# A change to a kernel

A Trainium2 kernel in raw Bass. Each change is traced through the code before it is run; then its result is given, and at the end why.

## The inputs

From the reference program:

~~~python
D_MODEL = 2048
BATCH = 1
SEQ = 512
DEPTH = 1
DEC_BATCH = 8
DEC_SEQ = 8
PAST_LEN = 2048
PAGE_SIZE = 128
MIX_WIDTH = D_MODEL
ATTN_WIDTH = MIX_WIDTH // 2
CONV_DIM = MIX_WIDTH - ATTN_WIDTH
HEAD_DIM = 64
N_HEADS = ATTN_WIDTH // HEAD_DIM
KV_HEADS = 4
Q_PER_KV = N_HEADS // KV_HEADS
KV_WIDTH = KV_HEADS * HEAD_DIM
N_BRANCH = 3
BLOCK = 64
N_SEL = 16
WINDOW = 512
CONV_W = 3
D_FF = 4 * D_MODEL
ALPHA = (2.0 * DEPTH) ** 0.25
BETA = (8.0 * DEPTH) ** -0.25
LN_EPS = 1e-5
Q_BLOCK = 32
NEG = -1e30
FORCED_SCORE = 1e9
PROJ_SPLITS = (ATTN_WIDTH, 2 * KV_WIDTH, 2 * KV_WIDTH, 2 * KV_WIDTH, N_HEADS * N_BRANCH, CONV_DIM, CONV_DIM, CONV_DIM)
PROJ_WIDTH = sum(PROJ_SPLITS)
kernel_name = 'nsa_shortconv_hymba_deepnorm_step'
_drawn_inputs = setup_inputs
def setup_inputs(seed: int = 0) -> dict:
    key = jax.random.key(seed)
    ks = jax.random.split(key, 20)
    nrm = jax.random.normal
    f32 = jnp.float32
    n_pages = PAST_LEN // PAGE_SIZE
    n_pool = (DEC_BATCH * n_pages * 5) // 4
    win_buf = min(WINDOW, PAST_LEN)
    page_table = jax.random.permutation(ks[6], n_pool)[:DEC_BATCH * n_pages].reshape(DEC_BATCH, n_pages).astype(jnp.int32)
    return {
        'x_prompt': nrm(ks[0], (BATCH, SEQ, D_MODEL), f32),
        'x_sample': nrm(ks[1], (DEC_BATCH, DEC_SEQ, D_MODEL), f32),
        'cache_cmp': nrm(ks[2], (DEPTH, n_pool, PAGE_SIZE, 2, KV_HEADS, HEAD_DIM), f32),
        'cache_slc': nrm(ks[3], (DEPTH, n_pool, PAGE_SIZE, 2, KV_HEADS, HEAD_DIM), f32),
        'cache_win': nrm(ks[4], (DEPTH, DEC_BATCH, win_buf, 2, KV_HEADS, HEAD_DIM), f32),
        'state_conv': nrm(ks[5], (DEPTH, DEC_BATCH, CONV_W - 1, CONV_DIM), f32),
        'page_table': page_table,
        'w_in': nrm(ks[7], (DEPTH, D_MODEL, PROJ_WIDTH), f32) * D_MODEL ** -0.5,
        'w_cmp_k': (1.0 + 0.1 * nrm(ks[8], (DEPTH, BLOCK, HEAD_DIM), f32)) / BLOCK,
        'w_cmp_v': (1.0 + 0.1 * nrm(ks[9], (DEPTH, BLOCK, HEAD_DIM), f32)) / BLOCK,
        'conv_w': nrm(ks[10], (DEPTH, CONV_W, CONV_DIM), f32) * CONV_W ** -0.5,
        'w_out': nrm(ks[11], (DEPTH, MIX_WIDTH, D_MODEL), f32) * (MIX_WIDTH ** -0.5 * BETA),
        'ln1_g': 1.0 + 0.02 * nrm(ks[12], (DEPTH, D_MODEL), f32),
        'ln1_b': 0.02 * nrm(ks[13], (DEPTH, D_MODEL), f32),
        'w_mlp1': nrm(ks[14], (DEPTH, D_MODEL, D_FF), f32) * D_MODEL ** -0.5,
        'w_mlp2': nrm(ks[15], (DEPTH, D_FF, D_MODEL), f32) * (D_FF ** -0.5 * BETA),
        'ln2_g': 1.0 + 0.02 * nrm(ks[16], (DEPTH, D_MODEL), f32),
        'ln2_b': 0.02 * nrm(ks[17], (DEPTH, D_MODEL), f32),
    }
def setup_inputs(seed=0):
    import zlib
    import numpy as np
    out = dict(_drawn_inputs(seed))
    spreads = {}
    factors = {'cache_cmp': 6.808,
     'cache_slc': 5.639,
     'w_cmp_k': 8.0,
     'w_cmp_v': 8.0,
     'ln1_g': 2.784,
     'ln1_b': 2.677,
     'ln2_g': 2.906,
     'ln2_b': 2.826}
    for name, (base, spread) in spreads.items():
        noise = np.random.default_rng([zlib.crc32(name.encode()), seed]).standard_normal(out[name].shape)
        drawn = base * np.exp(spread * noise) if base else spread * noise
        out[name] = jnp.asarray(drawn.astype(out[name].dtype))
    for name, factor in factors.items():
        out[name] = (out[name] * factor).astype(out[name].dtype)
    return out
~~~

## The kernel

This version passes the check below. Parts that the changes do not touch are left out, as marked.

~~~python
from contextlib import ExitStack
import numpy as np
import concourse.bass as bass
from concourse import mybir
ALU = mybir.AluOpType
ACT = mybir.ActivationFunctionType
AX = mybir.AxisListType
F32 = mybir.dt.float32
F32R = mybir.dt.float32r
I32 = mybir.dt.int32
U32 = mybir.dt.uint32
P = 128
D = 2048
TP = 512
NB, TS = 8, 8
TN = NB * TS
T = TP + TN
# ... lines 18 to 21 left out
PAST = PAGE * NPAGE
WIN = 512
HD = 64
G, R = 4, 4
BLK = 64
NBLK = PAST // BLK
PBLK = TP // BLK
# ... lines 29 to 33 left out
NEG = -1e30
SCALE = HD ** -0.5
ALPHA = 2.0 ** 0.25
KT = D // P
PT_TOK = TP // P
C_Q, C_KV, C_G, C_XIN = 0, 1024, 2560, 2608
C_BG, C_CG = C_XIN + CONV, C_XIN + 2 * CONV
NG = 3 * G * R
NKV = 12
KV_CMP, KV_SLC, KV_WIN = 0, 4, 8
# ... lines 44 to 46 left out
S_Q = S_CONV + 3 * NCONV
S_KV = S_Q + 8
S_OUT = S_KV + NKV
# ... lines 50 to 68 left out
        self.eng, self.sem, self.n, self.loop = eng, sem, 0, 0
# ... lines 70 to 73 left out
    def wait(self):
        self.eng.wait_ge(self.sem, self.loop + self.n)
# ... lines 76 to 86 left out
def build(nc, x_prompt, x_sample, cache_cmp, cache_slc, cache_win, state_conv, page_table, w_in, w_cmp_k,
# ... lines 88 to 91 left out
    with ctx:
        def sem(name):
            return ctx.enter_context(nc.semaphore(name))
        base = -(-nc.sbuf_base // 64) * 64
        W0 = base
        A0 = W0 + 6 * 8192
        B0 = A0 + 2 * KT * T * 4
        C0 = B0 + (8 + NKV) * T * 4
        K0 = C0 + KT * T * 4
        fixed = [K0]
        def at(name, offset, shape, dt=F32):
            return nc.alloc_sbuf_tensor_at(name, shape, dt, offset=offset)
# ... lines 104 to 118 left out
        q_t = at("q_t", B0, [P, R, 2, T])
        kv_t = at("kv_t", B0 + 8 * T * 4, [P, NKV, T])
        mix = at("mix", C0, [P, KT, T])
        xin = at("xin", C0, [P, T])
# ... lines 123 to 135 stand in the diff
        grp_of = at("grp_of", W0 + 47136, [P, G])
        pair_of = at("pair_of", W0 + 47168, [P, 2 * R * 2])
        before = at("before", W0 + 47232, [P, TS])
        gn = at("gn", W0 + 47264, [P, PT_TOK, NG])
        gs = at("gs", W0 + 48032, [P, 3, NB])
# ... lines 141 to 144 left out
        X0 = W0 + 52288
        tri = at("tri", C0 + 4736, [P, P // TS, TS])
        gexp = at("gexp", C0 + 5248, [NG, 3, P])
# ... lines 148 to 171 stand in the diff
        pq = [at(f"pq{i}", X0 + 24576 + 2048 * i, [P, TP]) for i in range(2)]
        pst = [at(f"pst{i}", X0 + 28672 + 64 * i, [P, 3, 2]) for i in range(4)]
        NS_COLS = PAST + TS + WIN + TS
# ... lines 175 to 200 left out
        ident = const("ident", [P, P])
# ... lines 202 to 218 left out
        ps = ctx.enter_context(nc.psum_tensor("ps", [P, 8, 512], F32))
        def banks(a, n, cols):
            return ps[:, a:a + n, 0:cols]
        def flat(a, cols, rows=P):
            return ps[0:rows, a:a + 2, :].rearrange("p b c -> p (b c)")[:, 0:cols]
# ... lines 224 to 228 left out
        s_par = sem("s_par")
        s_x = [sem(f"s_x{t}") for t in range(PT_TOK + 1)]
        s_asked, s_wcmp, s_pt, s_idx = sem("s_asked"), sem("s_wcmp"), sem("s_pt"), sem("s_idx")
        s_const = sem("s_const")
        s_w = [sem(f"s_w{i}") for i in range(2)]
        s_hi, s_lo, s_gemm, s_acc = sem("s_hi"), sem("s_lo"), sem("s_gemm"), sem("s_acc")
        s_tr = sem("s_tr")
        s_pre = sem("s_pre")
        s_xhi, s_xlo, s_xsave, s_small = sem("s_xhi"), sem("s_xlo"), sem("s_xsave"), sem("s_small")
        s_gath = [sem(f"s_gath{i}") for i in range(2)]
        s_idx1, s_gfree, s_part, s_sel, s_cmpv = sem("s_idx1"), sem("s_gfree"), sem("s_part"), sem("s_sel"), sem("s_cmpv")
        s_gate = sem("s_gate")
# ... lines 241 to 246 stand in the diff
        s_sg = [sem(f"s_sg{i}") for i in range(4)]
        s_wb, s_vn = [sem(f"s_wb{i}") for i in range(2)], [sem(f"s_vn{i}") for i in range(2)]
        t_i, t_qb, t_kt, t_ke, t_qk, t_se, t_mx, t_ex, t_sc, t_pt, t_pe, t_pv, t_of = (sem(n) for n in
            ("t_i", "t_qb", "t_kt", "t_ke", "t_qk", "t_se", "t_mx", "t_ex", "t_sc", "t_pt", "t_pe", "t_pv", "t_of"))
        t_oc, t_ot = sem("t_oc"), sem("t_ot")
        s_mhi, s_mlo = sem("s_mhi"), sem("s_mlo")
        s_xr = [sem(f"s_xr{i}") for i in range(XR)]
        l_mean, l_sub, l_sq, l_acc, l_eps, l_sd, l_mul, l_aff, l_lo = (sem(n) for n in
            ("l_mean", "l_sub", "l_sq", "l_acc", "l_eps", "l_sd", "l_mul", "l_aff", "l_lo"))
        l_sum, l_rep, s_pick = sem("l_sum"), sem("l_rep"), sem("s_pick")
        f_rl, f_f, f_h, f_l = sem("f_rl"), sem("f_f"), sem("f_h"), sem("f_l")
        o_tr, o_cp = sem("o_tr"), [sem(f"o_cp{i}") for i in range(2)]
        s_dve, s_pool = sem("s_dve"), sem("s_pool")
        s_zlT, s_zlv, s_zout, s_out = sem("s_zlT"), sem("s_zlv"), sem("s_zout"), sem("s_out")
        block = ctx.enter_context(nc.Block())
        def times_cmp(v, m):
            rows = gath[v][:, :, m * G * HD:(m + 1) * G * HD].rearrange("p j (g d) -> p j g d", g=G)
# ... lines 264 to 391 left out
        def _(pool):
            pc = Chain(pool, s_pool)
# ... lines 394 to 423 left out
            def cmp_gather(i, v):
# ... lines 425 to 428 left out
                pool.sem_inc(s_asked, 1)
# ... lines 430 to 432 left out
            with pool.Fori(0, NGATH // 2) as i:
                for v in range(2):
                    cmp_gather(i, v)
# ... lines 436 to 442 stand in the diff
                                       base=0, pattern=[[-TS, P // TS], [0, TS]], channel_multiplier=1))
            for br in range(3):
                pc(nc.gpsimd.affine_select(out=gexp[:, br, :].rearrange("c (h t) -> c h t", t=TS),
# ... lines 446 to 450 left out
            pc.wait()
            pc(nc.gpsimd.affine_select(out=tri[:, :, :], in_=tri[:, :, :], compare_op=ALU.is_ge, fill=0.0,
                                       base=-1, pattern=[[TS, P // TS], [1, TS]], channel_multiplier=-1))
# ... lines 454 to 462 stand in the diff
            pc(nc.gpsimd.affine_select(out=causal[:, :], in_=causal[:, :], compare_op=ALU.is_ge, fill=NEG,
                                       base=TP - P, pattern=[[-1, 2 * TP - P]], channel_multiplier=1))
            pc.wait()
            pool.sem_inc(s_mask, 1)
            def seq_q(h, i):
                pool.wait_ge(t_qk, 6 * h + 6 + 12 * i)
                nc.gpsimd.tensor_copy(sq_[h][:, :, :], qbd[:, bass.ds(2 * i + h, 1), :, :].rearrange("p b a n -> p (b a) n")).then_inc(t_qb, 1)
            def seq_gather(h, i):
                for hh in range(2):
                    pool.wait_ge(t_pv, 6 * h + 2 * hh + 2 + 12 * i)
                    nc.gpsimd.tensor_copy(idx1[2 * h + hh][:, :], idx[:, bass.ds(4 * i + 2 * h + hh, 1)]).then_inc(t_i, 1)
                    pool.wait_ge(t_i, 2 * h + hh + 1 + 4 * i)
                    pool.sem_inc(s_asked, 1)
# ... lines 476 to 482 stand in the diff
            seq_q(0, 0)
            seq_q(1, 0)
# ... lines 485 to 489 left out
        def split_hi(act, s, pairs=0):
            act.wait_ge(s_w[s % 2], raw_in(s, pairs))
            act.wait_ge(s_gemm, s + 1 + 2 * pairs)
            nc.scalar.activation(w_hi[s % 2][:, :], w_raw[s % 2][:, :], ACT.Copy).then_inc(s_hi, 1)
        def split_lo(dve, s, pairs=0):
            dve.wait_ge(s_hi, s + 1 + 2 * pairs)
            nc.vector.tensor_tensor(w_lo[s % 2][:, :], w_raw[s % 2][:, :], w_hi[s % 2][:, :].bitcast(F32),
                                    ALU.subtract).then_inc(s_lo, 1)
        def acc(s):
            return banks(2 * (s % 2), 2, TH)
        def y_copy(eng, n):
            q, t = n // (PT_TOK + 1), n % (PT_TOK + 1)
            rows = P if t < PT_TOK else TN
# ... lines 503 to 509 left out
        def _(act):
# ... lines 511 to 516 left out
            for m in range(4):
                act.dma_start(w_rows[:, m * HD:(m + 1) * HD], (w_cmp_k, w_cmp_v)[m // 2][0]).then_inc(s_wr, 16)
            def x_high(t):
                n = P if t < PT_TOK else TN
                for q in range(4):
                    act.wait_ge(s_tr, 4 * t + q + 1)
                    src = ps[:, 4 * (t % 2) + q, :].rearrange("p (k c) -> p k c", c=P)[:, :, 0:n]
                    nc.scalar.activation(x_hi[:, 4 * q:4 * q + 4, t * P:t * P + n], src, ACT.Copy).then_inc(s_xhi, 1)
            for t in range(PT_TOK + 1):
                if t == PT_TOK - 1:
                    split_hi(act, S_GATE)
                x_high(t)
# ... lines 529 to 556 stand in the diff
                for br in range(2):
                    last = nc.scalar.activation(pS[u % 4][:, br, 0:n], pS[u % 4][:, br, 0:n], ACT.Exp,
                                                bias=st[:, 0, br:br + 1], scale=-1.0, accum_out=st[:, 1, br:br + 1])
                last.then_inc(s_ex, 1)
            def p_q(a, r):
                nc.scalar.activation(pq[a][:, :], q_t[:, bass.ds(r, 1), a, 0:TP].rearrange("p r t -> p (r t)"), ACT.Copy, scale=SCALE).then_inc(s_q, 1)
            def p_act(r, last):
                for u in range(16):
# ... lines 565 to 567 left out
                    nc.scalar.activation(pT[u % 3][:, 0:2 * nk, :].rearrange("p x q -> p (x q)"), flat(4, 2 * nk * P), ACT.Copy).then_inc(s_pe, 1)
                    if u + 2 < 16 or not last:
                        p_exp(u + 2, r)
                    if u in (7, 13) and not last:
# ... lines 572 to 578 stand in the diff
            p_exp(1, 0)
            with act.Fori(0, R - 1) as r:
                p_act(r, False)
            p_act(R - 1, True)
            def k_copy(h, i, c):
# ... lines 584 to 586 left out
                nc.scalar.activation(kT[kp][:, :, :], banks(2 * kp, 2, 512), ACT.Copy).then_inc(t_ke, 1)
# ... lines 588 to 593 left out
            def p_copy(h, i, g):
                act.wait_ge(t_pt, 12 + 6 * h + g + 1 + 12 * i)
                act.wait_ge(t_pv, 6 * h + g + 7 + 12 * i)
                bank = 5 + 2 * (g % 2)
# ... lines 598 to 681 left out
        def _(dve):
# ... lines 683 to 750 left out
            def conv_y(s, it, c):
# ... lines 752 to 761 left out
                dve.sem_inc(s_acc, 1)
            def compress(i, v):
# ... lines 764 to 772 left out
                fold_rows(v % 2, 1, part[v % 2][:, :].unsqueeze(1)).then_inc(s_part, 1)
                dve.wait_ge(s_part, v + 1 + 4 * i)
# ... lines 775 to 782 stand in the diff
                for u in range(6):
                    s, c = S_CONV + u, 2 * i + u // 3
# ... lines 785 to 797 left out
            def keep(dst, s, it):
                done(s, it)
                nc.vector.tensor_copy(dst.rearrange("p (h t) -> p h t", h=2), acc(s)).then_inc(s_acc, 1)
# ... lines 801 to 805 left out
            nc.vector.tensor_copy(zl_rows[:, :], flat(4, CONV, 2 + 2 * NB)).then_inc(s_zlv, 1)
            def keep_pair(i):
                for u in range(2):
                    keep(kv_t[:, bass.ds(2 * i + u, 1), :].rearrange("p r t -> p (r t)"), S_KV + u, 2 * i)
                    split_lo(dve, S_KV + u + 2, i)
            for m in range(2):
                keep_pair(m)
                dve.wait_ge(s_acc, 2 + S_KV + 2 * m + 2)
                rows = kv_t[:, KV_CMP + 2 * m:KV_CMP + 2 * m + 2, 0:TP].rearrange("p a (n l) -> p a n l", l=BLK)
                dc(nc.vector.tensor_tensor(tmp[:, :, :, :], rows, wt[:, m, :].unsqueeze(1).unsqueeze(1).broadcast_to([P, 2, PBLK, BLK]), ALU.mult))
# ... lines 816 to 916 stand in the diff
                dc.wait()
            each(lambda b, row: nc.vector.max(m8[:, b, :], row))
# ... lines 919 to 922 left out
            each(lambda b, row: nc.vector.match_replace(row, m5[:, b, :], row, -2.0))
            dc(nc.vector.tensor_scalar(mb[:, :, :], vals[:, :, 0:NBLK], -1.5, NEG, ALU.is_gt, ALU.mult))
# ... lines 925 to 938 stand in the diff
                st, n = pst[u % 4], (UNIT_TILE[u % 8] + 1) * P
                dve.wait_ge(s_qk, u + 2 + 16 * r)
# ... lines 941 to 990 left out
            def k_part_max(h, i, c):
                dve.wait_ge(t_se, 1 + 6 * h + c + 1 + 12 * i)
                parts = (((PAST, TS, 4), (PAST + TS + WIN, TS, 6)) if c == 5 else ((PAST + TS, WIN, 5),) if c == 4 else ((c * 512, 512, c),))
# ... lines 994 to 1013 left out
            def s_out_add(h, i):
                dve.wait_ge(t_ot, h + 1 + 2 * i)
                for gl in range(2):
                    half = slice(gl * HD, (gl + 1) * HD)
# ... lines 1018 to 1156 left out
        def _(pe):
# ... lines 1158 to 1182 left out
            def gemm(s, it, acts, kts=KT, tiles=1, n=P, ready=None, before=0):
                pe.wait_ge(s_lo, s + 1 + it)
                pe.wait_ge(s_acc, s + 1 + it)
                hi, lo = w_hi[s % 2], w_lo[s % 2]
                a_hi, a_lo = acts
                for j in range(tiles):
                    out = banks(2 * (s % 2) + 4 * j, 2, TH)
                    for k in range(kts):
                        if ready is not None and j == 0:
                            pe.wait_ge(ready, before + k + 1)
                        at_ = (k * tiles + j) * n
                        for m, (w, x) in enumerate(((hi, a_hi), (hi, a_lo), (lo, a_hi))):
                            for h in range(2):
                                last = nc.tensor.matmul(out[:, h, :], w[:, at_:at_ + n], x[:, k, h * TH:(h + 1) * TH],
                                                        start=(k == 0 and m == 0), stop=(k == kts - 1 and m == 2))
                last.then_inc(s_gemm, 1)
            pe.wait_ge(s_xlo, XU)
            x_parts = (x_hi, x_lo)
# ... lines 1201 to 1215 left out
            with pe.Fori(0, R) as i:
                for u in range(2):
                    gemm(S_Q + u, 2 * i, x_parts)
            pe.wait_ge(s_cmpv, 2 + NB)
# ... lines 1220 to 1231 stand in the diff
                for m in range(NKV):
# ... lines 1233 to 1288 stand in the diff
                if j % 4 == 0:
                    pe.wait_ge(s_q, j // 4 + 1 + 2 * r)
                pe.wait_ge(s_mx, 2 * j + 2 + 16 * r)
                for br, kv in enumerate((KV_SLC, KV_WIN)):
                    for gl in range(2):
                        half = slice(gl * HD, (gl + 1) * HD)
# ... lines 1295 to 1305 left out
            def p_pv(j, r):
# ... lines 1307 to 1311 left out
                for x in range(2 * nk):
                    br, kt = x // nk, x % nk
                    for gl in range(2):
                        v0 = ((KV_SLC, KV_WIN)[br] + 2 + a) * P + gl * HD
                        last = nc.tensor.matmul(ps[gl * HD:(gl + 1) * HD, 6 + a, i * P:(i + 1) * P], kvn[:, kt, v0:v0 + HD],
# ... lines 1317 to 1323 stand in the diff
            pe.sem_inc(s_pt_, 4)
            pe.sem_inc(s_pv, 2)
            def p_pe(r, last):
# ... lines 1327 to 1350 left out
            def k_qk(h, i, c):
# ... lines 1352 to 1356 left out
                for m in range(1 if c < 5 else 2):
                    for a in range(2):
                        rows = slice(a * HD, (a + 1) * HD)
# ... lines 1360 to 1365 left out
            def s_turn(h, i, g):
                pe.wait_ge(t_sc, 6 * h + g + 1 + 12 * i)
                pe.wait_ge(t_pe, 6 * h + g + 1 + 12 * i)
                bank = 5 + 2 * (g % 2)
# ... lines 1370 to 1495 left out
~~~

## The check

Each version is built for the chip and then run in the instruction-level simulator with its race detector on. The run must end, and the outputs must be finite and agree with the reference within bounds. A version can fail by a data race, a semaphore race, a deadlock, NaN or inf, wrong values, a read of memory that it has not written, or a refusal by the build. The simulator fills memory that was never written with NaN and refuses most reads of bytes that still belong to an earlier tile.

## Change 1, to the kernel above

~~~diff
--- before.py
+++ after.py
@@ -123,13 +123,12 @@
         ZW = 2 + TP + NB * (2 + TS)
         zpad = at("zpad", C0 + 2304, [P, ZW])
         fir = at("fir", C0 + 4736, [P, ZW])
-        cmp_t0 = at("cmp_t0", C0 + 7168, [P, NB, 4, NBLK])
+        cmp_t0 = at("cmp_t0", C0 + 7168, [P, 4, NB, NBLK])
         gates0 = at("gates0", C0 + 11264, [P, T])
         st_in = at("st_in", B0 + 40960, [2 * NB, CONV])
         zl_rows = at("zl_rows", C0, [2 + 2 * NB, CONV])
         kvn = at("kvn", W0, [P, PT_TOK + 1, NKV * P])
         qbd = at("qbd", W0 + 30720, [P, NB, 2, P])
-        cmp_t = at("cmp_t", W0 + 38912, [P, NB, 4, NBLK])
         causal = at("causal", W0 + 43008, [P, 2 * TP - P])
         same = at("same", W0 + 46592, [P, P])
         tok_of = at("tok_of", W0 + 47104, [P, TS])
@@ -148,24 +147,27 @@
         gtmp = at("gtmp", X0 + 2048, [P, 3, TN])
         tmp = at("tmp", C0 + 13568, [P, 2, PBLK, BLK])
         kc = at("kc", C0 + 7040, [P, 4, PBLK])
-        kbd = at("kbd", C0 + 6784, [P, 2, 2 * PBLK])
+        kst = at("kst", C0 + 4096, [P, 2, 32])
+        st1 = at("st1", C0 + 4352, [P, PT_TOK * 16])
+        scT = at("scT", C0 + 13568, [P, TP])
+        sc = at("sc", C0 + 15616, [P, PT_TOK, P])
+        gn0 = at("gn0", C0 + 17664, [P, PT_TOK, NG])
         e8 = at("e8", X0 + 11520, [PBLK, P])
         vcn = at("vcn", X0 + 12032, [PBLK, G * HD])
-        vbd = at("vbd", X0 + 14080, [P, 2 * R, P])
-        sc = at("sc", X0 + 18176, [P, PT_TOK, P])
+        vbd = at("vbd", X0 + 14080, [P, 2, P])
+        in_pair = at("in_pair", X0 + 15104, [P, 4])
+        ssT = at("ssT", X0 + 18176, [P, 2 * P])
         cbias = at("cbias", C0 + 6912, [P, PT_TOK, PBLK])
-        st1 = at("st1", X0 + 20352, [P, PT_TOK * 16])
-        st2 = at("st2", X0 + 20608, [P, PT_TOK * 16])
         pct = at("pct", X0 + 20864, [P, TP])
         ss = at("ss", X0 + 22912, [P, NB, NBLK])
         pg = at("pg", X0 + 23936, [P, NB, NBLK])
         vals = at("vals", X0 + 24960, [P, NB, 40])
         st3 = at("st3", X0 + 26304, [P, NB])
         st4 = at("st4", X0 + 26336, [P, NB])
-        m8 = at("m8", X0 + 38656, [P, NB, 8])
-        m5 = at("m5", X0 + 38912, [P, NB, 8])
-        pcts = at("pcts", X0 + 26368, [NBLK, NB, P])
-        vcs = at("vcs", X0 + 30464, [NBLK, NB, 2, P])
+        m8 = at("m8", X0 + 27648, [P, NB, 8])
+        m5 = at("m5", X0 + 27904, [P, NB, 8])
+        pcts = at("pcts", X0 + 26368, [P, 2, P])
+        vcs = at("vcs", X0 + 30464, [P, 2, 2, P])
         pS = [at(f"pS{i}", X0 + 4096 * i, [P, 2, TP]) for i in range(4)]
         pT = [at(f"pT{i}", X0 + (16384, 20480, 65536)[i], [P, 8, P]) for i in range(3)]
         assert X0 + 65536 + 4096 <= B0
@@ -241,6 +243,7 @@
         s_wr = sem("s_wr")
         s_kvT, s_kvn, s_kvout = sem("s_kvT"), sem("s_kvn"), sem("s_kvout")
         s_one, s_b, s_a = sem("s_one"), sem("s_b"), sem("s_a")
+        s_kst, s_ct, s_cv, s_ca, s_qz = sem("s_kst"), sem("s_ct"), sem("s_cv"), sem("s_ca"), sem("s_qz")
         s_mask = sem("s_mask")
         s_q, s_qk, s_mx, s_ex, s_sc, s_pt_, s_pe, s_pv, s_of = (sem(n) for n in
             ("s_q", "s_qk", "s_mx", "s_ex", "s_sc", "s_ptr", "s_pe", "s_pv", "s_of"))
@@ -436,7 +439,7 @@
             pool.wait_ge(s_acc, 2 + S_Q)
             pc(nc.gpsimd.memset(tri[:, :, :], 1.0))
             pc(nc.gpsimd.memset(gexp[:, :, :], 0.0))
-            pc(nc.gpsimd.memset(kbd[:, :, :], 0.0))
+            pc(nc.gpsimd.memset(kst[:, :, :], 0.0))
             pc(nc.gpsimd.memset(cbias[:, :, :], 0.0))
             pc.wait()
             pc(nc.gpsimd.affine_select(out=tri[:, :, :], in_=tri[:, :, :], compare_op=ALU.is_ge, fill=0.0,
@@ -454,9 +457,8 @@
             pc.wait()
             pool.sem_inc(s_mask, 1)
             pool.wait_ge(s_gemm, 2 + S_OUT)
-            pool.wait_ge(s_cmpv, 2 + NB)
-            pc(nc.gpsimd.tensor_copy(cmp_t[:, :, :, :].rearrange("p b m n -> p (b m n)"),
-                                     cmp_t0[:, :, :, :].rearrange("p b m n -> p (b m n)")))
+            nc.gpsimd.memset(qbd[:, :, :, :], 0.0).then_inc(s_qz, 1)
+            pool.wait_ge(s_qz, 1)
             pc(nc.gpsimd.memset(wmask[:, :], 0.0))
             pc(nc.gpsimd.memset(causal[:, :], 0.0))
             pc.wait()
@@ -476,7 +478,6 @@
                     nc.gpsimd.indirect_dma_start(
                         sg[2 * h + hh][:, :, :].rearrange("p j c -> p (j c)"), None, slc_rows,
                         bass.IndirectOffsetOnAxis(ap=idx1[2 * h + hh][:, 0:1], axis=0)).then_inc(s_sg[2 * h + hh], 16)
-            pool.wait_ge(s_b, 10)
             seq_gather(0, 0)
             pool.wait_ge(s_pv, 2 + UNITS)
             pool.wait_ge(s_of, 2 + 2 * R)
@@ -529,28 +530,40 @@
             split_hi(act, S_CONV)
             act.wait_ge(s_gate, 1)
             nc.scalar.activation(gates0[0:NG, :], gates0[0:NG, :], ACT.Sigmoid).then_inc(s_gate, 1)
-            with act.Fori(0, (S_OUT - 2) // 2) as i:
+            with act.Fori(0, (S_KV + 5) // 2) as i:
                 for u in range(2):
                     split_hi(act, 2 + u, i)
-            split_hi(act, S_OUT - 1)
+            split_hi(act, S_KV + 7)
+            act.wait_ge(s_ct, 1)
+            nc.scalar.activation(scT[:, :], ps[:, 6, :], ACT.Copy).then_inc(s_ca, 1)
+            split_hi(act, S_KV + 8)
+            split_hi(act, S_KV + 9)
+            act.wait_ge(s_cv, 2)
+            nc.scalar.activation(sc[:, :, :], sc[:, :, :], ACT.Exp, scale=SCALE).then_inc(s_ca, 1)
+            split_hi(act, S_KV + 10)
+            split_hi(act, S_KV + 11)
+            act.wait_ge(s_ct, 3)
+            act.wait_ge(s_gemm, 2 + S_OUT)
+            nc.scalar.activation(pct[:, :], ps[:, 7, :], ACT.Copy).then_inc(s_a, 1)
             for t in range(PT_TOK + 1):
                 n = P if t < PT_TOK else TN
                 act.wait_ge(s_kvT, t + 1)
                 nc.scalar.activation(kvn[0:n, t, :].rearrange("p (b c) -> p b c", b=3), ps[0:n, 3 * (t % 2):3 * (t % 2) + 3, :], ACT.Copy).then_inc(s_kvn, 1)
-            act.wait_ge(s_b, 3)
-            nc.scalar.activation(sc[:, :, :], sc[:, :, :], ACT.Exp, scale=SCALE).then_inc(s_a, 1)
-            act.wait_ge(s_b, 4)
+            act.wait_ge(s_one, 5)
+            nc.scalar.activation(vcs[:, :, :, :].rearrange("p c a n -> p (c a n)"), ps[:, 5, :], ACT.Copy).then_inc(s_a, 1)
+            act.wait_ge(s_b, 5)
             nc.scalar.activation(ss[:, :, :], ss[:, :, :], ACT.Exp).then_inc(s_a, 1)
-            act.wait_ge(s_one, 7)
-            nc.scalar.activation(pct[:, :], ps[:, 0, :], ACT.Copy).then_inc(s_a, 1)
+            act.wait_ge(s_zout, 32)
+            def cmp_out(r, a, bank):
+                nc.scalar.activation(mix[:, 2 * r + a, 0:TP], ps[:, bank, :], ACT.Copy).then_inc(s_a, 1)
+            act.wait_ge(s_one, 6)
+            for r in range(R):
+                cmp_out(r, 0, r)
             act.wait_ge(s_one, 9)
-            nc.scalar.activation(pcts[:, :, :].rearrange("p b n -> p (b n)"), flat(5, NB * P, NBLK), ACT.Copy).then_inc(s_a, 1)
+            nc.scalar.activation(pcts[:, :, :].rearrange("p c n -> p (c n)"), ps[:, 6, 2 * P:4 * P], ACT.Copy).then_inc(s_a, 1)
             act.wait_ge(s_one, 10)
-            nc.scalar.activation(vcs[:, :, :, :].rearrange("p (c b) a n -> p c (b a n)", c=4), ps[0:NBLK, 0:4, :], ACT.Copy).then_inc(s_a, 1)
-            act.wait_ge(s_zout, 32)
-            for j in range(2 * R):
-                act.wait_ge(s_one, 11 + j)
-                nc.scalar.activation(mix[:, j, 0:TP], ps[:, j % 4, :], ACT.Copy).then_inc(s_a, 1)
+            for r in range(R):
+                cmp_out(r, 1, (4, 0, 1, 7)[r])
             def p_exp(u, r):
                 act.wait_ge(s_mx, u + 3 + 16 * r)
                 st, n = pst[u % 4], (UNIT_TILE[u % 8] + 1) * P
@@ -572,7 +585,7 @@
                         act.wait_ge(s_qk, 1 + (8 if u == 7 else 16) + 16 * r)
                         p_q(u // 13, r + 1)
             act.sem_inc(s_pe, 1)
-            act.wait_ge(s_b, 10)
+            act.wait_ge(s_b, 8)
             p_q(0, 0)
             p_q(1, 0)
             p_exp(0, 0)
@@ -775,8 +788,8 @@
                 dve.sem_inc(s_gfree, 1)
             def keep_cmp(i, h):
                 dve.wait_ge(s_sel, 2 + 2 * h + 2 + 4 * i)
-                nc.vector.tensor_copy(cmp_t0[:, bass.ds(2 * i + h, 1), :, :].rearrange("p b m n -> p (b m n)"),
-                                      ps[:, 4 + h, 0:4 * NBLK]).then_inc(s_cmpv, 1)
+                nc.vector.tensor_copy(cmp_t0[:, :, bass.ds(2 * i + h, 1), :].rearrange("p m b n -> p (b m) n"),
+                                      ps[:, 4 + h, 0:4 * NBLK].rearrange("p (m n) -> p m n", m=4)).then_inc(s_cmpv, 1)
             dve.wait_ge(s_wcmp, 32)
             split_lo(dve, S_CONV + 1)
             for i in dc.turns(NCONV // 2, 42):
@@ -816,101 +829,107 @@
                 dc.wait()
                 dc(nc.vector.tensor_reduce(kc[:, 2 * m:2 * m + 2, :], tmp[:, :, :, :], AX.X, ALU.add))
                 dc.wait()
-            with dve.Fori(2, NKV // 2 - 1) as i:
-                keep_pair(i)
-            keep(kv_t[:, NKV - 2, :], S_KV + NKV - 2, 0)
-            keep(kv_t[:, NKV - 1, :], S_KV + NKV - 1, 0)
-            dc(nc.vector.memset(qbd[:, :, :, :], 0.0))
             dve.wait_ge(s_mask, 1)
+            for a in range(2):
+                for gl in range(2):
+                    half = slice(gl * HD, (gl + 1) * HD)
+                    last = nc.vector.tensor_copy(kst[half, a, a * 16 + gl * PBLK:a * 16 + (gl + 1) * PBLK], kc[half, a, :])
+            last.then_inc(s_kst, 1)
+            keep_pair(2)
+            dve.wait_ge(s_ct, 1)
+            nc.vector.tensor_copy(gn0[:, :, :].rearrange("p t c -> p (t c)"), ps[:, 7, 0:PT_TOK * NG]).then_inc(s_cv, 1)
+            keep_pair(3)
+            heads = sc[:, :, :].rearrange("p i (x n) -> p (i x) n", n=PBLK)
+            dve.wait_ge(s_ct, 2)
+            dc(nc.vector.tensor_tensor(sc[:, :, :].rearrange("p i (x n) -> p i x n", n=PBLK),
+                                       ps[:, 7, :].rearrange("p (i x n) -> p i x n", i=PT_TOK, n=PBLK),
+                                       cbias[:, :, :].unsqueeze(2).broadcast_to([P, PT_TOK, 16, PBLK]), ALU.add))
+            dc.wait()
+            dc(nc.vector.tensor_reduce(st1[:, :], heads, AX.X, ALU.max))
+            dc.wait()
+            dc(nc.vector.tensor_scalar(st1[:, :], st1[:, :], NEG / 10, None, ALU.max))
+            dc.wait()
+            nc.vector.tensor_tensor(heads, heads, st1[:, :].unsqueeze(2).broadcast_to([P, PT_TOK * 16, PBLK]), ALU.subtract).then_inc(s_cv, 1)
+            keep(kv_t[:, 8, :], S_KV + 8, 0)
+            split_lo(dve, S_KV + 10)
+            dve.wait_ge(s_ca, 2)
+            dc(nc.vector.tensor_reduce(st1[:, :], heads, AX.X, ALU.add))
+            dc.wait()
+            dc(nc.vector.tensor_scalar(st1[:, :], st1[:, :], 1e-30, None, ALU.max))
+            dc.wait()
+            dc(nc.vector.reciprocal(st1[:, :], st1[:, :]))
+            dc.wait()
+            dve.wait_ge(s_cv, 1)
+            for i in range(PT_TOK):
+                parts = st1[:, i * 16:(i + 1) * 16].rearrange("p (r a g) -> p r a g", r=R, a=2)
+                dc(nc.vector.tensor_tensor(parts, parts, gn0[:, i, :].rearrange("p (a g r m) -> p m r a g", a=2, g=2, r=R)[:, 0], ALU.mult))
+            dc.wait()
+            nc.vector.tensor_tensor(heads, heads, st1[:, :].unsqueeze(2).broadcast_to([P, PT_TOK * 16, PBLK]), ALU.mult).then_inc(s_cv, 1)
+            keep(kv_t[:, 9, :], S_KV + 9, 0)
+            split_lo(dve, S_KV + 11)
+            keep(kv_t[:, 10, :], S_KV + 10, 0)
+            keep(kv_t[:, 11, :], S_KV + 11, 0)
+            dve.wait_ge(s_qz, 1)
+            for gl in range(2):
+                half = slice(gl * HD, (gl + 1) * HD)
+                for a in range(2):
+                    g = 2 * a + gl
+                    last = nc.vector.tensor_scalar(qbd[half, :, a, g * 32:(g + 1) * 32].rearrange("p b (r t) -> p b r t", r=R),
+                                                   q_t[half, :, a, TP:T].rearrange("p r (b t) -> p b r t", b=NB), SCALE, None, ALU.mult)
+            last.then_inc(s_b, 1)
             dc(nc.vector.tensor_reduce(tok_of[:, :], ident[:, :].rearrange("p (x t) -> p t x", t=TS), AX.X, ALU.add))
             dc(nc.vector.tensor_reduce(grp_of[:, :], ident[:, :].rearrange("p (g x) -> p g x", g=G), AX.X, ALU.add))
             dc(nc.vector.tensor_reduce(pair_of[:, :], ident[:, :].rearrange("p (j n) -> p j n", n=PBLK), AX.X, ALU.add))
-            dc(nc.vector.tensor_reduce(before[:, :], tri[:, :, :].rearrange("p x t -> p t x"), AX.X, ALU.add))
             dc(nc.vector.tensor_copy(e8[:, :].rearrange("n (x m) -> n x m", m=PBLK),
                                      ident[0:PBLK, 0:PBLK].unsqueeze(1).broadcast_to([PBLK, P // PBLK, PBLK])))
             dc.wait()
+            dve.wait_ge(s_one, 1)
+            dc(nc.vector.tensor_tensor(gtmp[:, :, :].rearrange("p m (b t) -> p (m b) t", t=TS),
+                                       ps[:, 7, 0:3 * TN].rearrange("p (x t) -> p x t", t=TS),
+                                       tok_of[:, :].unsqueeze(1).broadcast_to([P, 3 * NB, TS]), ALU.mult))
+            nc.vector.tensor_copy(vcn[:, :], ps[0:PBLK, 6, 0:G * HD]).then_inc(s_b, 1)
+            dc.wait()
+            dc(nc.vector.tensor_reduce(gs[:, :, :].rearrange("p m b -> p (m b)"),
+                                       gtmp[:, :, :].rearrange("p m (b t) -> p (m b) t", t=TS), AX.X, ALU.add))
+            dc(nc.vector.tensor_reduce(in_pair[:, :], pair_of[:, :].rearrange("p (r x) -> p x r", r=R), AX.X, ALU.add))
+            dve.wait_ge(s_one, 2)
+            nc.vector.tensor_copy(ssT[:, :], ps[:, 6, 2 * P:4 * P]).then_inc(s_b, 1)
+            dc(nc.vector.tensor_reduce(before[:, :], tri[:, :, :].rearrange("p x t -> p t x"), AX.X, ALU.add))
+            dc(nc.vector.tensor_copy(gn[:, :, :].rearrange("p t c -> p (t c)"), gn0[:, :, :].rearrange("p t c -> p (t c)")))
+            dc.wait()
+            dve.wait_ge(s_one, 3)
+            dve.wait_ge(s_b, 3)
+            nc.vector.tensor_tensor(vbd[:, :, :].rearrange("p a (g d) -> p (a g) d", g=2),
+                                    ps[:, 7, 0:G * HD].rearrange("p (x d) -> p x d", d=HD),
+                                    in_pair[:, :].unsqueeze(2).broadcast_to([P, G, HD]), ALU.mult).then_inc(s_b, 1)
+            dve.wait_ge(s_one, 4)
+            seqs = ps[:, 6, 0:NB * NBLK].rearrange("p (b n) -> p b n", b=NB)
+            dc(nc.vector.tensor_reduce(st3[:, :], seqs, AX.X, ALU.max))
+            dc.wait()
+            nc.vector.tensor_tensor(ss[:, :, :], seqs, st3[:, :].unsqueeze(2).broadcast_to([P, NB, NBLK]), ALU.subtract).then_inc(s_b, 1)
             for g in range(G):
                 dc(nc.vector.tensor_scalar(same[:, g * 32:(g + 1) * 32].rearrange("p (r t) -> p r t", r=R),
                                            tok_of[:, :].unsqueeze(1).broadcast_to([P, R, TS]), grp_of[:, g:g + 1], None, ALU.mult))
+            dc(nc.vector.memset(vals[:, :, :], -1.0))
+            dve.wait_ge(s_a, 3)
+            dc(nc.vector.tensor_reduce(st4[:, :], ss[:, :, :], AX.X, ALU.add))
+            dc.wait()
+            dc(nc.vector.reciprocal(st4[:, :], st4[:, :]))
+            dc.wait()
+            nc.vector.tensor_tensor(ss[:, :, :], ss[:, :, :], st4[:, :].unsqueeze(2).broadcast_to([P, NB, NBLK]), ALU.mult).then_inc(s_b, 1)
+            dve.wait_ge(s_b, 6)
+            nc.vector.tensor_tensor(pg[:, :, :], ss[:, :, :], gs[:, 0, :].unsqueeze(2).broadcast_to([P, NB, NBLK]), ALU.mult).then_inc(s_b, 1)
             for m in range(2):
                 dc(nc.vector.tensor_scalar(nmask[:, m, :], before[:, :], NEG, None, ALU.mult))
-            for gl in range(2):
-                half = slice(gl * HD, (gl + 1) * HD)
-                dc(nc.vector.tensor_copy(kbd[half, :, gl * PBLK:(gl + 1) * PBLK], kc[half, 0:2, :]))
-                for a in range(2):
-                    g = 2 * a + gl
-                    dc(nc.vector.tensor_scalar(qbd[half, :, a, g * 32:(g + 1) * 32].rearrange("p b (r t) -> p b r t", r=R),
-                                               q_t[half, :, a, TP:T].rearrange("p r (b t) -> p b r t", b=NB), SCALE, None, ALU.mult))
             for m, kv in enumerate((KV_SLC, KV_WIN)):
                 dc(nc.vector.tensor_copy(kn[:, m, :, :], kv_t[:, kv:kv + 2, TP:T]))
-            dc.wait()
-            dve.sem_inc(s_b, 1)
-            dve.wait_ge(s_one, 1)
-            dc(nc.vector.tensor_copy(gn[:, :, :].rearrange("p t c -> p (t c)"), ps[:, 6, 0:PT_TOK * NG]))
-            dve.wait_ge(s_one, 2)
-            dc(nc.vector.tensor_tensor(gtmp[:, :, :].rearrange("p m (b t) -> p (m b) t", t=TS),
-                                       ps[:, 7, 0:3 * TN].rearrange("p (x t) -> p x t", t=TS),
-                                       tok_of[:, :].unsqueeze(1).broadcast_to([P, 3 * NB, TS]), ALU.mult))
-            dc.wait()
-            dc(nc.vector.tensor_reduce(gs[:, :, :].rearrange("p m b -> p (m b)"),
-                                       gtmp[:, :, :].rearrange("p m (b t) -> p (m b) t", t=TS), AX.X, ALU.add))
             dve.wait_ge(s_mask, 2)
             dc(nc.vector.tensor_scalar(wmask[:, :].rearrange("p (j c) -> p j c", j=4)[:, :, 0:2],
                                        before[:, :].rearrange("p (q j) -> p j q", j=4), -NEG, NEG, ALU.mult, ALU.add))
-            dve.wait_ge(s_one, 3)
-            nc.vector.tensor_copy(vcn[:, :], ps[0:PBLK, 0, 0:G * HD]).then_inc(s_b, 1)
-            dve.wait_ge(s_one, 4)
-            dc(nc.vector.tensor_tensor(sc[:, :, :].rearrange("p i (x n) -> p i x n", n=PBLK),
-                                       ps[:, 1, :].rearrange("p (i x n) -> p i x n", i=PT_TOK, n=PBLK),
-                                       cbias[:, :, :].unsqueeze(2).broadcast_to([P, PT_TOK, 16, PBLK]), ALU.add))
-            dc.wait()
-            heads = sc[:, :, :].rearrange("p i (x n) -> p (i x) n", n=PBLK)
-            dc(nc.vector.tensor_reduce(st1[:, :], heads, AX.X, ALU.max))
-            dc.wait()
-            dc(nc.vector.tensor_scalar(st1[:, :], st1[:, :], NEG / 10, None, ALU.max))
-            dc.wait()
-            dve.wait_ge(s_b, 2)
-            nc.vector.tensor_tensor(heads, heads, st1[:, :].unsqueeze(2).broadcast_to([P, PT_TOK * 16, PBLK]), ALU.subtract).then_inc(s_b, 1)
-            dve.wait_ge(s_one, 5)
-            seqs = ps[:, 2, 0:NB * NBLK].rearrange("p (b n) -> p b n", b=NB)
-            dc(nc.vector.tensor_reduce(st3[:, :], seqs, AX.X, ALU.max))
-            dc.wait()
-            dve.wait_ge(s_b, 3)
-            nc.vector.tensor_tensor(ss[:, :, :], seqs, st3[:, :].unsqueeze(2).broadcast_to([P, NB, NBLK]), ALU.subtract).then_inc(s_b, 1)
-            dve.wait_ge(s_one, 6)
-            for a in range(2):
-                last = nc.vector.tensor_tensor(
-                    vbd[:, a:2 * R:2, :].rearrange("p r (g d) -> p r g d", g=2),
-                    ps[:, 3, a * P:(a + 1) * P].rearrange("p (g d) -> p g d", g=2).unsqueeze(1).broadcast_to([P, R, 2, HD]),
-                    pair_of[:, :].rearrange("p (r a g) -> p a r g", a=2, g=2)[:, a].unsqueeze(3).broadcast_to([P, R, 2, HD]), ALU.mult)
-            last.then_inc(s_b, 1)
-            dve.wait_ge(s_a, 1)
-            dc(nc.vector.tensor_reduce(st2[:, :], heads, AX.X, ALU.add))
-            dc.wait()
-            dc(nc.vector.tensor_scalar(st2[:, :], st2[:, :], 1e-30, None, ALU.max))
-            dc.wait()
-            dc(nc.vector.reciprocal(st2[:, :], st2[:, :]))
-            dc.wait()
-            for i in range(PT_TOK):
-                dc(nc.vector.tensor_tensor(st1[:, i * 16:(i + 1) * 16].rearrange("p (r a g) -> p r a g", r=R, a=2),
-                                           st2[:, i * 16:(i + 1) * 16].rearrange("p (r a g) -> p r a g", r=R, a=2),
-                                           gn[:, i, :].rearrange("p (a g r m) -> p m r a g", a=2, g=2, r=R)[:, 0], ALU.mult))
-            dc.wait()
-            nc.vector.tensor_tensor(heads, heads, st1[:, :].unsqueeze(2).broadcast_to([P, PT_TOK * 16, PBLK]), ALU.mult).then_inc(s_b, 1)
-            dve.wait_ge(s_a, 2)
-            dc(nc.vector.tensor_reduce(st4[:, :], ss[:, :, :], AX.X, ALU.add))
-            dc.wait()
-            dc(nc.vector.reciprocal(st4[:, :], st4[:, :]))
-            dc.wait()
-            nc.vector.tensor_tensor(ss[:, :, :], ss[:, :, :], st4[:, :].unsqueeze(2).broadcast_to([P, NB, NBLK]), ALU.mult).then_inc(s_b, 1)
-            dve.wait_ge(s_b, 7)
-            nc.vector.tensor_tensor(pg[:, :, :], ss[:, :, :], gs[:, 0, :].unsqueeze(2).broadcast_to([P, NB, NBLK]), ALU.mult).then_inc(s_b, 1)
-            dc(nc.vector.memset(vals[:, :, :], -1.0))
             dve.wait_ge(s_one, 8)
             dc.wait()
-            dc(nc.vector.tensor_copy(vals[:, :, 1:NBLK - 1], ps[:, 4, 0:NB * NBLK].rearrange("p (b n) -> p b n", b=NB)[:, :, 1:NBLK - 1]))
-            dc.wait()
-            dve.sem_inc(s_b, 1)
+            dc(nc.vector.tensor_copy(vals[:, :, 1:NBLK - 1], ps[:, 6, 0:NB * NBLK].rearrange("p (b n) -> p b n", b=NB)[:, :, 1:NBLK - 1]))
+            dc.wait()
             def each(op):
                 for b in range(NB):
                     dc(op(b, vals[:, b, :]))
@@ -925,14 +944,16 @@
             dc.wait()
             dc(nc.vector.memset(mb[:, :, 0:1], 0.0))
             dc(nc.vector.memset(mb[:, :, NBLK - 1:NBLK], 0.0))
-            dve.wait_ge(s_one, 19)
-            outs = flat(4, NB * P).rearrange("p (b a g x) -> p b a g x", b=NB, a=2, g=2)
+            dve.wait_ge(s_one, 11)
             for gl in range(2):
+                half = slice(gl * HD, (gl + 1) * HD)
                 for a in range(2):
-                    half = slice(gl * HD, (gl + 1) * HD)
-                    dc(nc.vector.tensor_copy(mix[half, a:2 * R:2, TP:T].rearrange("p r (b t) -> p b r t", b=NB),
-                                             outs[half, :, a, gl, :].rearrange("p b (r t) -> p b r t", r=R)))
-            dve.wait_ge(s_a, 5 + 2 * R)
+                    for c in range(2):
+                        x = (2 * c + a) * HD + gl * 32
+                        dc(nc.vector.tensor_copy(
+                            mix[half, a:2 * R:2, TP + c * 4 * TS:TP + (c + 1) * 4 * TS].rearrange("p r (j t) -> p j r t", j=4),
+                            ps[half, 2:6, x:x + 32].rearrange("p j (r t) -> p j r t", r=R)))
+            dve.wait_ge(s_a, 12)
             dc.wait()
             dve.sem_inc(s_b, 1)
             def p_scores(u, r):
@@ -1220,12 +1241,35 @@
             for c in range(NCONV):
                 last = nc.tensor.transpose(flat(4, CONV, 2 + 2 * NB)[:, c * P:(c + 1) * P], zlast[:, c, :], ident[:, :])
             last.then_inc(s_zlT, 1)
-            with pe.Fori(0, NKV // 2) as i:
-                for u in range(2):
-                    gemm(S_KV + u, 2 * i, x_parts)
+            for u in range(6):
+                gemm(S_KV + u, 0, x_parts)
+            pe.wait_ge(s_kst, 1)
+            for a in range(2):
+                for r in range(R):
+                    nc.tensor.matmul(ps[32 * r:32 * r + 32, 6, :], kst[:, a, :], q_t[:, r, a, 0:TP], start=(a == 0), stop=(a == 1),
+                                     tile_position=(0, 32 * r))
+            pe.wait_ge(s_gate, 2)
+            for t in range(PT_TOK):
+                last = nc.tensor.transpose(ps[:, 7, t * NG:(t + 1) * NG], gates0[0:NG, t * P:(t + 1) * P], ident[0:NG, 0:NG])
+            last.then_inc(s_ct, 1)
+            for u in range(6, 8):
+                gemm(S_KV + u, 0, x_parts)
+            pe.wait_ge(s_ca, 1)
+            pe.wait_ge(s_cv, 1)
+            for t in range(PT_TOK):
+                last = nc.tensor.transpose(ps[:, 7, t * P:(t + 1) * P], scT[:, t * P:(t + 1) * P], ident[:, :])
+            last.then_inc(s_ct, 1)
+            for u in range(8, 10):
+                gemm(S_KV + u, 0, x_parts)
+            pe.wait_ge(s_cv, 3)
+            for t in range(PT_TOK):
+                last = nc.tensor.transpose(ps[:, 7, t * P:(t + 1) * P], sc[:, t, :], ident[:, :])
+            last.then_inc(s_ct, 1)
+            for u in range(10, 12):
+                gemm(S_KV + u, 0, x_parts)
             pe.wait_ge(s_acc, 2 + S_OUT)
             pe.wait_ge(s_zlv, 1)
-            for t in range(PT_TOK + 1):
+            def kv_turn(t):
                 n = P if t < PT_TOK else TN
                 if t >= 2:
                     pe.wait_ge(s_kvn, t - 1)
@@ -1233,56 +1277,62 @@
                     last = nc.tensor.transpose(ps[0:n, 3 * (t % 2) + m // 4, (m % 4) * P:(m % 4 + 1) * P],
                                                kv_t[:, m, t * P:t * P + n], ident[:, :])
                 last.then_inc(s_kvT, 1)
-            pe.wait_ge(s_gate, 2)
-            for t in range(PT_TOK):
-                last = nc.tensor.transpose(ps[:, 6, t * NG:(t + 1) * NG], gates0[0:NG, t * P:(t + 1) * P], ident[0:NG, 0:NG])
+            kv_turn(0)
+            pe.wait_ge(s_a, 1)
+            for m in range(3):
+                nc.tensor.matmul(ps[:, 7, m * TN:(m + 1) * TN], gexp[:, m, :], gates0[0:NG, TP:T], start=True, stop=True)
+            for a in range(2):
+                last = nc.tensor.transpose(ps[0:PBLK, 6, a * P:(a + 1) * P], kc[:, 2 + a, :], ident[:, :])
             last.then_inc(s_one, 1)
-            pe.wait_ge(s_mask, 1)
-            for m in range(3):
-                last = nc.tensor.matmul(ps[:, 7, m * TN:(m + 1) * TN], gexp[:, m, :], gates0[0:NG, TP:T], start=True, stop=True)
+            kv_turn(1)
+            pe.wait_ge(s_b, 1)
+            for c in range(2):
+                for a in range(2):
+                    for j in range(4):
+                        last = nc.tensor.matmul(ps[32 * j:32 * j + 32, 6, (2 + c) * P:(3 + c) * P], cmp_t0[:, a, 4 * c + j, :],
+                                                qbd[:, 4 * c + j, a, :], start=(a == 0), stop=(a == 1), tile_position=(0, 32 * j))
             last.then_inc(s_one, 1)
-            pe.wait_ge(s_b, 1)
+            kv_turn(2)
+            pe.wait_ge(s_b, 2)
+            nc.tensor.matmul(ps[:, 7, 0:G * HD], e8[:, :], vcn[:, :], start=True, stop=True).then_inc(s_one, 1)
+            kv_turn(3)
+            pe.wait_ge(s_b, 3)
+            for c in range(2):
+                last = nc.tensor.transpose(ps[:, 6, c * P:(c + 1) * P], ssT[:, c * P:(c + 1) * P], ident[:, :])
+            last.then_inc(s_one, 1)
+            kv_turn(4)
+            pe.wait_ge(s_kvn, PT_TOK)
+            for c in range(2):
+                for a in range(2):
+                    x = 2 * c + a
+                    last = nc.tensor.transpose(ps[:, 5, x * P:(x + 1) * P], cmp_t0[:, 2 + a, 4 * c:4 * c + 4, :].rearrange("p b n -> p (b n)"), ident[:, :])
+            last.then_inc(s_one, 1)
+            pe.wait_ge(s_b, 4)
             pe.wait_ge(s_kvn, PT_TOK + 1)
-            for a in range(2):
-                last = nc.tensor.transpose(ps[0:PBLK, 0, a * P:(a + 1) * P], kc[:, 2 + a, :], ident[:, :])
+            def cmp_pv(r, a, bank):
+                rows = slice(32 * r, 32 * r + 32)
+                return nc.tensor.matmul(ps[:, bank, :], vbd[rows, a, :], pct[rows, :], start=True, stop=True)
+            for r in range(R):
+                last = cmp_pv(r, 0, r)
             last.then_inc(s_one, 1)
-            for i in range(PT_TOK):
-                for r in range(R):
-                    for a in range(2):
-                        o = i * P + (2 * r + a) * 16
-                        last = nc.tensor.matmul(ps[:, 1, o:o + 16], q_t[:, r, a, i * P:(i + 1) * P], kbd[:, a, :], start=True, stop=True)
+            cmp_pv(0, 1, 4).then_inc(s_one, 1)
+            pe.wait_ge(s_b, 6)
+            nc.tensor.matmul(ps[:, 6, 0:NB * NBLK], same[:, :], ss[:, :, :].rearrange("p b n -> p (b n)"), start=True, stop=True).then_inc(s_one, 1)
+            pe.wait_ge(s_b, 7)
+            for c in range(2):
+                last = nc.tensor.transpose(ps[:, 6, (2 + c) * P:(3 + c) * P], pg[:, 4 * c:4 * c + 4, :].rearrange("p b n -> p (b n)"), ident[:, :])
             last.then_inc(s_one, 1)
-            pe.wait_ge(s_mask, 2)
-            for b in range(NB):
+            pe.wait_ge(s_a, 5)
+            for r in range(1, R):
+                last = cmp_pv(r, 1, (4, 0, 1, 7)[r])
+            last.then_inc(s_one, 1)
+            pe.wait_ge(s_a, 9)
+            for c in range(2):
                 for a in range(2):
-                    last = nc.tensor.matmul(ps[:, 2, b * NBLK:(b + 1) * NBLK], qbd[:, b, a, :], cmp_t[:, b, a, :], start=(a == 0), stop=(a == 1))
-            last.then_inc(s_one, 1)
-            pe.wait_ge(s_b, 2)
-            nc.tensor.matmul(ps[:, 3, 0:G * HD], e8[:, :], vcn[:, :], start=True, stop=True).then_inc(s_one, 1)
-            pe.wait_ge(s_b, 6)
-            for i in range(PT_TOK):
-                last = nc.tensor.transpose(ps[:, 0, i * P:(i + 1) * P], sc[:, i, :], ident[:, :])
-            last.then_inc(s_one, 1)
-            pe.wait_ge(s_b, 7)
-            nc.tensor.matmul(ps[:, 4, 0:NB * NBLK], same[:, :], ss[:, :, :].rearrange("p b n -> p (b n)"), start=True, stop=True).then_inc(s_one, 1)
-            pe.wait_ge(s_b, 8)
-            for b in range(NB):
-                last = nc.tensor.transpose(flat(5, NB * P, NBLK)[:, b * P:(b + 1) * P], pg[:, b, :], ident[:, :])
-            last.then_inc(s_one, 1)
-            pe.wait_ge(s_a, 3)
-            for b in range(NB):
-                for a in range(2):
-                    m = 2 * b + a
-                    last = nc.tensor.transpose(ps[0:NBLK, m // 4, (m % 4) * P:(m % 4 + 1) * P], cmp_t[:, b, 2 + a, :], ident[:, :])
-            last.then_inc(s_one, 1)
-            for j in range(2 * R):
-                pe.wait_ge(s_a, 5 + max(0, j - 3))
-                nc.tensor.matmul(ps[:, j % 4, :], vbd[:, j, :], pct[:, :], start=True, stop=True).then_inc(s_one, 1)
-            pe.wait_ge(s_b, 9)
-            for b in range(NB):
-                for a in range(2):
-                    o = (2 * b + a) * HD
-                    last = nc.tensor.matmul(flat(4, NB * P)[:, o:o + HD], vcs[:, b, a, :], pcts[:, b, a * HD:(a + 1) * HD], start=True, stop=True)
+                    for j in range(4):
+                        rows = slice(32 * j, 32 * j + 32)
+                        last = nc.tensor.matmul(ps[:, 2 + j, (2 * c + a) * HD:(2 * c + a + 1) * HD], vcs[rows, c, a, :],
+                                                pcts[rows, c, a * HD:(a + 1) * HD], start=True, stop=True)
             last.then_inc(s_one, 1)
             def p_qk(j, r):
                 a, n = j // 4 % 2, (UNIT_TILE[2 * j % 8] + 1) * P
@@ -1317,7 +1367,7 @@
                                                 pT[(2 * j + gl) % 3][:, x, :], start=(x == 0), stop=(x == 2 * nk - 1))
                         if x == 2 * nk - 1:
                             last.then_inc(s_pv, 1)
-            pe.wait_ge(s_b, 10)
+            pe.wait_ge(s_b, 8)
             for first in (t_qk, t_pv, t_pt):
                 pe.sem_inc(first, 12)
             pe.sem_inc(s_qk, 1)
~~~

### Trace

1. The hunks.
- Layout: `cmp_t0` becomes [P,4,NB,NBLK] and `cmp_t` goes. New are `kst`, `scT`, `gn0`, `in_pair`, `ssT`. `st1` and `sc` move to C0; `vbd`, `pcts`, `vcs`, `m8`, `m5` are reshaped or moved.
- New semaphores: `s_kst`, `s_ct`, `s_cv`, `s_ca`, `s_qz`.
- Pool: zeroes `kst` and `qbd`, drops the `cmp_t` copy and `wait_ge(s_b, 10)`.
- Act: the split loop is shortened, the last splits interleave with the `scT`, `sc`, `pct` work; `s_a` is renumbered.
- Vector: `keep_cmp` layout, prompt softmax moved among the keeps, `s_b` ends at 8.
- PE: gemms unrolled, score matmuls into bank 6, transposes into bank 7, `s_one` ends at 11.

2. The act loop. T = 576 and KT·T·4 = 36864. CONV_DIM = 1024 gives 8 tiles, and `NCONV // 2` turns of 6 slabs fit NCONV = 8. The S_CONV line is left out. Both `split_hi(act, S_GATE)` and `split_hi(act, S_CONV)` precede a loop starting at slab 2, so S_CONV = 1, S_Q = 25, S_KV = 33, S_OUT = 45. The old count (45−2)//2 = 21 ends at slab 43, then 44. The new count 38//2 = 19 covers slabs 2..39, then S_KV+7 = 40 up to 44. Every slab is split once.

3. Gemm counts. In `gemm`, slab 0 waits `s_acc >= 1`, and slab s must follow the keep of s−2, so the counters start at 2. After the keep of slab s, `s_acc` = s+3. This agrees with `2 + S_KV + 2 * m + 2` after `keep_pair(m)`. The vector `split_lo` calls cover +2..+9 in pairs 0..3, then +10 and +11.

4. Can the interleave form a cycle?
- `s_kst` follows pairs 0,1 and `s_mask >= 1`. Gemms +4, +5 need only keeps +2, +3 and splits done in pair 1.
- `s_ct` = 1 follows. Act splits +7 (needs gemm +5), copies `scT`, then splits +8 (needs gemm +6).
- Vector pair 2 splits +6, +7, copies `gn0` (`s_cv` = 1), and pair 3 splits +8, +9.
- PE passes `s_ca >= 1`, `s_cv >= 1` and makes `s_ct` = 2. The subtract makes `s_cv` = 2. Act splits +9, runs Exp (`s_ca` = 2), then splits +10.
- Vector order is keep +8, then `split_lo(dve, S_KV + 10)`. That needs act's split +10, which needs Exp and gemm +8. Both are available, so `s_cv` = 3, `s_ct` = 3, and gemms +10, +11 run.
No wait depends on a later step of its own engine.

5. Later counts. `s_a`: `pct` 1, `vcs` 2, Exp 3, `cmp_out` 4..7, `pcts` 8, `cmp_out` 9..12. `s_b`: `qbd` 1, `vcn` 2, `ssT` 3, `vbd` 4, `ss` 5, 6, `pg` 7, final 8. `s_one` has 11 increments, matching `dve.wait_ge(s_one, 11)`. PE's `s_a >= 9` needs `s_one >= 10`, given just before. Each of these has one incrementing engine.

6. New C0 bytes. `kst` 4096..4352 lies inside `zpad` (2304 + 594·4 = 4680), and `st1` 4352..4608 does too. The pool memset follows `pool.wait_ge(s_acc, 2 + S_Q)`, after the convolution's `s_acc` increments. `scT` 13568..15616 and `sc` 15616..17664 share `tmp` (4096 bytes). Its last reader, the `kc` reduce, ends with `dc.wait()` before the `s_kst` copies, and the `scT` write waits `s_ct >= 1`, behind `s_kst`. `gates0` ends at 13568, so `gn0` at 17664 is clear of `gates0`.

7. `kst` contents. Columns a·16+gl·8 are written on half gl, the rest is zero from the memset, read after `s_mask >= 1`. The `tile_position=(0, 32 * r)` column equals the output's start partition. The transposed index r·32+a·16+gl·8+n matches `"p (r a g)"`.

8. Accumulation in bank 6. First group: four quadrants, one start each, then a = 1 adds. Second group: for c = 0 both a are finished before c = 1 starts, so the clear by c = 1 removes bits only, and no group is left open.

9. Bank 7 in sequence. The gate transposes are read by `gn0` before PE passes `s_cv >= 1`. The `scT` transposes are read by the add, which completes before `s_cv` 2 and 3. The `sc` transposes are read by `pct` (`s_a` = 1), which PE awaits before the `gexp` matmuls. The `e8` matmul waits `s_b >= 2`, raised by the `vcn` copy issued after the `gtmp` read on the same FIFO queue.

10. Bank 6 after `kv_turn(0)`. PE writes `ps[0:PBLK, 6, a * P:(a + 1) * P]`, columns 0..255, partitions 0..7, and makes `s_one` = 1. Vector then issues `nc.vector.tensor_copy(vcn[:, :], ps[0:PBLK, 6, 0:G * HD]).then_inc(s_b, 1)`, which makes `s_b` = 2. PE meanwhile runs `kv_turn(1)`, whose only printed wait is under `if t >= 2`. It then does `pe.wait_ge(s_b, 1)` and writes `ps[32 * j:32 * j + 32, 6, (2 + c) * P:(3 + c) * P]`. For j = 0, c = 0 that is partitions 0..31, columns 256..383 of bank 6.

11. Does anything order that write against the `vcn` read? `s_b` = 1 comes from the `qbd` scaling, issued before five constant operations, a `dc.wait()`, `s_one >= 1`, the `gtmp` product and the `vcn` copy. PE's `wait_ge(s_b, 2)` stands only after these matmuls and `kv_turn(2)`. So a TensorE write and a VectorE read fall unordered on bank 6, quadrant 0. The columns are disjoint (0..255 against 256..511). The Trainium skill, page "PSUM — Partial Sum Buffer", states that two engines on one bank and quadrant collide even at different columns, and that guards go by bank and quadrant. This is a bank conflict, and no wait closes it on any schedule.

12. Remaining bank 6 traffic. The `ssT` transposes wait `s_b >= 3`, after both reads. The `same` matmul waits `s_b >= 6`, after the `seqs` reads. Then PE waits `s_b >= 7` and transposes `pg` into columns 256..511, while vector reads `ps[:, 6, 0:NB * NBLK]` into `vals` after `s_one >= 8`. The old `dve.sem_inc(s_b, 1)` after that copy is removed, and `s_b` = 7 is raised before it. This is a second unordered pair on bank 6, all quadrants. Act's `pcts` read of bank 6 after `s_one >= 9` is likewise unordered with that vector read.

13. Other banks. `cmp_pv(r, 0, r)` uses a separate bank per row tile and waits `s_kvn >= 5`. After `s_a >= 5`, banks 0 and 1 are copied out; bank 7 was freed by `s_b >= 4`. The last matmuls write banks 2..5 after `s_a >= 9`, which covers the copies of banks 2, 3, 4 and `vcs` from 5.

14. The dropped pool wait. `seq_gather(0, 0)` now writes `sg` without `s_b >= 10`; it still waits `t_pv >= 2`, which PE raises after `pe.wait_ge(s_b, 8)`. That order survives. `cmp_t0` (7168..11264) overlaps `mix` rows 3, 4 (6912..11520). Row 4 is written after `s_one >= 6`, later than PE's last `cmp_t0` read at `s_one` = 5.

15. Weighing. Counts, layouts and the interleave close, and the build should accept the operands. The first fault is that of step 11, the PE score matmuls into bank 6 against the `vcn` copy, unordered on every schedule. Step 12 follows with the same kind. The columns differ, which leaves some room for the detector to stay silent, but the check counts bank conflicts. The forecast is a data race on PSUM bank 6.

Verdict before the run: it fails with a data race (chance of passing: 22 in 100).

### Result

The version failed with a data race.

~~~text
PsumBankConflict: PSUM bank conflict (core 0): DVE READ(ps) and the earlier PE WRITE(ps) both use PSUM bank 6, partitions 0-31, and nothing orders them: the earlier instruction is PE instruction #4538 and engine DVE is only synchronized with PE instructions through #4521.
Prior Instruction I-6975 :  PE Matmult out=[dt.float32@ps_set+3328:[[4096, 32], [1, 128]]] in=[dt.float32@qbd_75_set+128:[[2048, 128], [1, 128]], dt.float32@cmp_t0_70_set+256:[[1024, 128], [1, 32]]] start_tensor_calc=False stop_tensor_calc=True tile_size=(128, 32) tile_position=(0, 0) 
Current Instruction I-2718 : DVE TensorCopy out=[dt.float32@vcn_99_set:[[256, 8], [1, 256]]] in=[dt.float32@ps_set+3072:[[4096, 8], [1, 256]]]  update:S[s_b]++1
~~~

## Trying a fix

Steps 10 and 11 already found it: the message's DVE read is the `vcn` copy, partitions 0-7 of bank 6, raising `s_b` to 2, against PE #4538, `tile_position=(0, 0)`, released by `s_b` 1. Step 12's `vals` read against the `pg` transposes is the same slip, mended too.

~~~diff
--- before.py
+++ after.py
@@ -931,4 +931,5 @@
             dc(nc.vector.tensor_copy(vals[:, :, 1:NBLK - 1], ps[:, 6, 0:NB * NBLK].rearrange("p (b n) -> p b n", b=NB)[:, :, 1:NBLK - 1]))
             dc.wait()
+            dve.sem_inc(s_cv, 1)
             def each(op):
                 for b in range(NB):
@@ -1286,5 +1287,5 @@
             last.then_inc(s_one, 1)
             kv_turn(1)
-            pe.wait_ge(s_b, 1)
+            pe.wait_ge(s_b, 2)
             for c in range(2):
                 for a in range(2):
@@ -1320,4 +1321,5 @@
             nc.tensor.matmul(ps[:, 6, 0:NB * NBLK], same[:, :], ss[:, :, :].rearrange("p b n -> p (b n)"), start=True, stop=True).then_inc(s_one, 1)
             pe.wait_ge(s_b, 7)
+            pe.wait_ge(s_cv, 4)
             for c in range(2):
                 last = nc.tensor.transpose(ps[:, 6, (2 + c) * P:(3 + c) * P], pg[:, 4 * c:4 * c + 4, :].rearrange("p b n -> p (b n)"), ident[:, :])
~~~

Waiting for `s_b` 2 puts the score matmuls after the `vcn` read; that copy needs only `s_one` 1, already raised. `s_cv` 4 puts the `pg` transposes, and so the `pcts` read, after the `vals` read, which needs `s_one` 8 and `s_mask` 2, neither behind the new wait. The `s_b` totals stay. The remaining risk is a hidden fault in unprinted tile addresses or in the row-tiled matmuls; the printed banks close. Chance of passing: 82 in 100.

The patched version passed the check.

The run confirms that the patched version passes; it was not run on a chip. The patch cures the reported fault by ordering the accesses. The need of the `s_cv` hunk is argued from code, not shown by a run. The score matmuls lose their overlap with the `vcn` copy. The `pg` transposes now also stand behind the `vals` copy, and so behind `s_mask` 2. The change's parts stay. The printed code shows no further place to mend.

## Why change 1 failed

The Trainium skill, page "PSUM — Partial Sum Buffer", gives the rule: engines are kept apart by bank and quadrant, not by column. On a chip the error and a wrong read can follow whenever the two overlap in time.

Before the change, `vcn` read bank 0 and the sequence scores went to bank 2, so the `s_b` wait for the matmul inputs had no reader of the same bank to cover.

The trace in hindsight. Steps 10 and 11 decided it and named the reported pair; step 15's doubt over disjoint columns is settled by the message. Step 12's second fault was mended in the same try, so no run showed it by itself.

Step 14 checks only row 4 of the two `mix` rows that overlap `cmp_t0`; row 3 is written after `s_one >= 10`, also safe. One number is false: step 11 counts five constant operations after the `qbd` scaling, but four stand before that `dc.wait()` (`tok_of`, `grp_of`, `pair_of`, `e8`), since the `before` reduce moves later. The verdict does not rest on it.

Steps 2 and 3 inferred S_CONV and the counters' start, which left-out lines set; step 14 assumed that `t_pv` starts at zero.

To carry over. When a change packs several results into different columns of one PSUM bank, check that each PE write is ordered, directly or through other waits, against every other engine's access to that bank and quadrant, reads and writes alike. A wait that only delivers the matmul's inputs need not do this. Disjoint columns give no protection.
